# MoE item loop: destination rows and source tokens of an item computed by one pair of matmuls, with the destination kept in SBUF until its store

A Trainium2 kernel in raw Bass, reviewed for correctness before it was run.

## The reference

~~~python
import jax, jax.numpy as jnp
from jax import lax
import numpy as np
D_MODEL = 1024
BATCH = 1
SEQ = 256
DEPTH = 2
CHUNK = 64
PLE_DIM = 256
EPS = 1e-6
N_EVEN = (DEPTH + 1) // 2
N_ODD = DEPTH // 2
MIX_WIDTH = D_MODEL
A_HEADS = 8
A_HEAD_DIM = MIX_WIDTH // 2 // A_HEADS
A_WIDTH = A_HEADS * A_HEAD_DIM
GMLP_BLOCK = 128
B_WIDTH = MIX_WIDTH - A_WIDTH
CONV_W = 3
AB_IN = 2 * A_WIDTH + 3 * B_WIDTH
C_HEAD_DIM = 128
C_HEADS = D_MODEL // C_HEAD_DIM
C_WIDTH = C_HEADS * C_HEAD_DIM
D_FF = ((8 * D_MODEL // 3 + 127) // 128) * 128
N_EXPERTS = 8
TOP_K = 2
E_FF = 7 * D_MODEL // 2
kernel_name = "hybrid_gmlp_shortconv_hgrn2_moe_trunk"
def rms_norm(x, g):
    xf = x.astype(jnp.float32)
    y = xf * lax.rsqrt(jnp.mean(xf * xf, axis=-1, keepdims=True) + EPS)
    return (y * g.astype(jnp.float32)).astype(x.dtype)
def layer_norm(x, g, b):
    xf = x.astype(jnp.float32)
    mu = jnp.mean(xf, axis=-1, keepdims=True)
    xc = xf - mu
    y = xc * lax.rsqrt(jnp.mean(xc * xc, axis=-1, keepdims=True) + EPS)
    return (y * g.astype(jnp.float32) + b.astype(jnp.float32)).astype(x.dtype)
def swiglu(h, w_gu, w_down):
    gate, up = jnp.split(h @ w_gu, 2, axis=-1)
    return (jax.nn.silu(gate) * up) @ w_down
def gmlp_spatial_gate(u, v, ln_g, ln_b, w_s, b_s):
    bsz, s, _ = u.shape
    nb = s // GMLP_BLOCK
    v = v.reshape(bsz, s, A_HEADS, A_HEAD_DIM)
    v = layer_norm(v, ln_g.reshape(A_HEADS, A_HEAD_DIM), ln_b.reshape(A_HEADS, A_HEAD_DIM))
    v = v.reshape(bsz, nb, GMLP_BLOCK, A_HEADS, A_HEAD_DIM)
    chunk_id = jnp.arange(GMLP_BLOCK) // CHUNK
    mask = chunk_id[None, :] <= chunk_id[:, None]
    w = jnp.where(mask[None], w_s, 0)
    f = jnp.einsum('hij,bnjhd->bnihd', w, v) + b_s.T[:, :, None]
    return u * f.reshape(bsz, s, A_WIDTH)
def causal_depthwise_conv(x, w):
    return lax.conv_general_dilated(
        x, w[:, None, :], window_strides=(1,), padding=[(CONV_W - 1, 0)],
        dimension_numbers=('NWC', 'WIO', 'NWC'), feature_group_count=x.shape[-1])
def mixer_ab(h, w_in, a_ln_g, a_ln_b, a_ws, a_bs, b_conv, w_out):
    z = h @ w_in
    u, v, xb, cg, bg = jnp.split(
        z, [A_WIDTH, 2 * A_WIDTH, 2 * A_WIDTH + B_WIDTH, 2 * A_WIDTH + 2 * B_WIDTH], axis=-1)
    ya = gmlp_spatial_gate(jax.nn.gelu(u), jax.nn.gelu(v), a_ln_g, a_ln_b, a_ws, a_bs)
    yb = bg * causal_depthwise_conv(cg * xb, b_conv)
    return jnp.concatenate([ya, yb], axis=-1) @ w_out
def hgrn2(h, w_in, lb, o_norm_g, w_out):
    bsz, s, _ = h.shape
    n = s // CHUNK
    q, f, i, g = jnp.split(h @ w_in, 4, axis=-1)
    forget = lb + (1.0 - lb) * jax.nn.sigmoid(f.astype(jnp.float32))
    log_f = jnp.log(forget)
    k = 1.0 - forget
    q = jax.nn.silu(q.astype(jnp.float32))
    i = i.astype(jnp.float32)
    def to_chunks(t):
        return t.reshape(bsz, n, CHUNK, C_HEADS, C_HEAD_DIM).transpose(1, 0, 3, 2, 4)
    causal = jnp.tril(jnp.ones((CHUNK, CHUNK), dtype=bool))
    def step(state, inp):
        qc, kc, ic, lfc = inp
        b = jnp.cumsum(lfc, axis=2)
        o_inter = jnp.einsum('bhtk,bhkv->bhtv', qc * jnp.exp(b), state)
        diff = b[:, :, :, None, :] - b[:, :, None, :, :]
        decay = jnp.exp(jnp.where(causal[:, :, None], diff, -jnp.inf))
        attn = jnp.einsum('bhtk,bhsk,bhtsk->bhts', qc, kc, decay)
        o = o_inter + jnp.einsum('bhts,bhsv->bhtv', attn, ic)
        b_last = b[:, :, -1:, :]
        k_dec = kc * jnp.exp(b_last - b)
        new_state = jnp.exp(b_last[:, :, 0, :])[..., None] * state + \
            jnp.einsum('bhsk,bhsv->bhkv', k_dec, ic)
        return new_state, o
    state0 = jnp.zeros((bsz, C_HEADS, C_HEAD_DIM, C_HEAD_DIM), jnp.float32)
    _, o = lax.scan(step, state0, (to_chunks(q), to_chunks(k), to_chunks(i), to_chunks(log_f)))
    o = o.transpose(1, 0, 3, 2, 4).reshape(bsz, s, C_HEADS, C_HEAD_DIM).astype(h.dtype)
    o = rms_norm(o, o_norm_g.reshape(C_HEADS, C_HEAD_DIM)).reshape(bsz, s, C_WIDTH)
    return (o * jax.nn.silu(g)) @ w_out
def moe_swiglu(h, w_router, b_router, w_gu, w_down):
    logits = (h @ w_router).astype(jnp.float32) + b_router.astype(jnp.float32)
    top_logit, top_idx = lax.top_k(logits, TOP_K)
    top_w = jax.nn.softmax(top_logit, axis=-1)
    gates = jnp.sum(jax.nn.one_hot(top_idx, N_EXPERTS, dtype=jnp.float32) * top_w[..., None], axis=-2)
    gates = gates.astype(h.dtype)
    out = jnp.zeros_like(h)
    for e in range(N_EXPERTS):
        out = out + gates[..., e:e + 1] * swiglu(h, w_gu[e], w_down[e])
    return out
def setup_inputs(seed: int = 0) -> dict:
    key = jax.random.key(seed)
    ks = iter(jax.random.split(key, 32))
    f32 = jnp.float32
    def nrm(shape, scale):
        return jax.random.normal(next(ks), shape, f32) * scale
    return {
        "x": nrm((BATCH, SEQ, D_MODEL), 1.0),
        "p": nrm((DEPTH, BATCH, SEQ, PLE_DIM), 1.0),
        "norm_g": 1.0 + nrm((DEPTH, 4, D_MODEL), 0.1),
        "w_in_ab": nrm((N_EVEN, D_MODEL, AB_IN), D_MODEL ** -0.5),
        "a_ln_g": 1.0 + nrm((N_EVEN, A_WIDTH), 0.1),
        "a_ln_b": nrm((N_EVEN, A_WIDTH), 0.1),
        "a_ws": nrm((N_EVEN, A_HEADS, GMLP_BLOCK, GMLP_BLOCK), GMLP_BLOCK ** -0.5),
        "a_bs": 1.0 + nrm((N_EVEN, A_HEADS, GMLP_BLOCK), 0.1),
        "b_conv": nrm((N_EVEN, CONV_W, B_WIDTH), CONV_W ** -0.5),
        "w_out_ab": nrm((N_EVEN, MIX_WIDTH, D_MODEL), MIX_WIDTH ** -0.5),
        "ffn_w_gu": nrm((N_EVEN, D_MODEL, 2 * D_FF), D_MODEL ** -0.5),
        "ffn_w_down": nrm((N_EVEN, D_FF, D_MODEL), D_FF ** -0.5),
        "w_in_c": nrm((N_ODD, D_MODEL, 4 * C_WIDTH), D_MODEL ** -0.5),
        "lb_param": nrm((DEPTH, C_WIDTH), 0.5),
        "c_onorm_g": 1.0 + nrm((N_ODD, C_WIDTH), 0.1),
        "w_out_c": nrm((N_ODD, C_WIDTH, D_MODEL), C_WIDTH ** -0.5),
        "w_router": nrm((N_ODD, D_MODEL, N_EXPERTS), D_MODEL ** -0.5),
        "b_router": nrm((N_ODD, N_EXPERTS), 0.01),
        "e_w_gu": nrm((N_ODD, N_EXPERTS, D_MODEL, 2 * E_FF), D_MODEL ** -0.5),
        "e_w_down": nrm((N_ODD, N_EXPERTS, E_FF, D_MODEL), E_FF ** -0.5),
        "ple_w_proj": nrm((DEPTH, PLE_DIM, D_MODEL), PLE_DIM ** -0.5),
        "ple_w_gate": nrm((DEPTH, D_MODEL, D_MODEL), D_MODEL ** -0.5),
    }
def reference(x, p, norm_g, w_in_ab, a_ln_g, a_ln_b, a_ws, a_bs, b_conv, w_out_ab,
              ffn_w_gu, ffn_w_down, w_in_c, lb_param, c_onorm_g, w_out_c,
              w_router, b_router, e_w_gu, e_w_down, ple_w_proj, ple_w_gate):
    sm = jax.nn.softmax(lb_param.astype(jnp.float32), axis=0)
    lower_bounds = jnp.cumsum(sm, axis=0) - sm[0:1]
    for layer in range(DEPTH):
        j = layer // 2
        hn = rms_norm(x, norm_g[layer, 0])
        if layer % 2 == 0:
            mix = mixer_ab(hn, w_in_ab[j], a_ln_g[j], a_ln_b[j], a_ws[j], a_bs[j],
                           b_conv[j], w_out_ab[j])
        else:
            mix = hgrn2(hn, w_in_c[j], lower_bounds[layer], c_onorm_g[j], w_out_c[j])
        x = x + rms_norm(mix, norm_g[layer, 1])
        hn = rms_norm(x, norm_g[layer, 2])
        if layer % 2 == 0:
            ffn = swiglu(hn, ffn_w_gu[j], ffn_w_down[j])
        else:
            ffn = moe_swiglu(hn, w_router[j], b_router[j], e_w_gu[j], e_w_down[j])
        x = x + rms_norm(ffn, norm_g[layer, 3])
        gate = jax.nn.sigmoid(x @ ple_w_gate[layer])
        x = x + gate * (p[layer] @ ple_w_proj[layer])
    return x
_drawn_inputs = setup_inputs
def setup_inputs(seed=0):
    import zlib
    import numpy as np
    out = dict(_drawn_inputs(seed))
    spreads = {}
    factors = {}
    for name, (base, spread) in spreads.items():
        noise = np.random.default_rng([zlib.crc32(name.encode()), seed]).standard_normal(out[name].shape)
        drawn = base * np.exp(spread * noise) if base else spread * noise
        out[name] = __import__('jax').numpy.asarray(drawn.astype(out[name].dtype))
    for name, factor in factors.items():
        out[name] = (out[name] * factor).astype(out[name].dtype)
    return out
~~~

## The kernel before

This version passed the check below.

Parts that the change does not touch are left out, as marked.

~~~python
from contextlib import ExitStack
import concourse.bass as bass
from concourse import mybir
ALU = mybir.AluOpType
ACT = mybir.ActivationFunctionType
AXX = mybir.AxisListType.X
F32 = mybir.dt.float32
F32R = mybir.dt.float32r
BF16 = mybir.dt.bfloat16
I32 = mybir.dt.int32
U8 = mybir.dt.uint8
P = 128
RING = 6
RAW = 3
GW = 2048
HW = GW // 2
N = 512
EPS = 1e-6
V_N00, V_N02, V_N10, V_N12, V_LB0, V_LB1, V_ABS, V_CONV, V_ON, V_COLS = 0, 8, 16, 24, 32, 40, 48, 56, 68, 76
def trunk(nc, x_d, pT_d, columns_d, norm_g, w_in_ab, a_ln_g, a_ln_b, wsT_d, w_out_ab, ffn_w_gu,
          ffn_w_down, w_in_c, c_onorm_g, w_out_c, w_router, b_router, e_w_gu, e_w_down,
          ple_w_proj, ple_w_gate, out_d):
    _, SEQ, D = x_d.shape
    T = SEQ // P
    KT = D // P
    HK = KT // 2
    FF = ffn_w_down.shape[1]
    FB = FF // 256
    E = e_w_down.shape[1]
    EF = e_w_down.shape[2]
    EU = EF // N
    ITEM = 6 * EU
    XTRA = T * P * 2 // (P + 1)
    ITEMS = E + XTRA
    HEADS, HD = 8, 128
    AH, AD = wsT_d.shape[1], a_ln_g.shape[1] // wsT_d.shape[1]
    AW = AH * AD
    G_AB = 0
    G_OUT = G_AB + 2 * 5
    G_FFN = G_OUT + 4
    G_PLE0 = G_FFN + 3 * FB
    G_INC = G_PLE0 + 5
    G_OUTC = G_INC + 16
    G_MOE = G_OUTC + 4
    assert G_MOE % RING == 0 and ITEM % RING == 0 and G_MOE % RAW == 0
    with ExitStack() as ctx:
        def sb(name, shape, dt=F32):
            return ctx.enter_context(nc.sbuf_tensor(name, shape, dt))
        def sem(name):
            return ctx.enter_context(nc.semaphore(name))
# ... lines 51 to 60 left out
        SC = sb("SC", [P, 9 * 1024 + 8])
        ident = sb("ident", [P, P])
        ones = sb("ones", [P, P])
        before = sb("before", [P, P])
# ... lines 65 to 78 left out
        marks_cur = sb("marks_cur", [P, 4 + 2 * T])
        marks = marks_cur[:, 0:4]
        cur = marks_cur[:, 4:4 + 2 * T].rearrange("p (k t) -> p k t", k=2)
        PS = ctx.enter_context(nc.psum_tensor("PS", [P, 8, N], F32))
        def area(k, n=1):
# ... lines 84 to 114 left out
        fT = xn[:, :, :].rearrange("p t n -> p (t n)").rearrange("p (h s) -> p h s", h=HEADS)
        tot = area(6)
        oo = area(0, 2).rearrange("p (t n) -> p t n", t=T)
        osq = (junk[:, :].bitcast(F32), area(3))
        gg = xn
        acc = area(0, 2).rearrange("p (t n) -> p t n", t=T)
        yo = area(0)
        xg_rows = area(1)
        ROWS = 2 * SEQ
        ybuf = nc.dram_tensor("ybuf", [ROWS + P, D], F32).ap()
        xbuf = nc.dram_tensor("xbuf", [SEQ, D], F32).ap()
        spare = seg[:, :, :].rearrange("p k n -> p (k n)").bitcast(F32)
        row = spare[:, 0:T * (ITEMS + 2)].rearrange("p (t j) -> p t j", t=T)
        dst = spare[:, 64:65].bitcast(I32)
        origin = spare[:, 65:66].bitcast(I32)
        token = spare[:, 106:106 + T]
        by_rank = spare[:, 66:66 + 2 * T].rearrange("p (k t) -> p k t", k=2)
        itab = spare[0:1, 96:104].bitcast(I32)
        part_gate = spare[:, 72:72 + T * E]
        ye_hi, ye_lo = xT_hi[:, :, P:2 * P], xT_lo[:, :, P:2 * P]
        sel = SC[:, 4 * 1024:4 * 1024 + T * P].rearrange("p (t c) -> p t c", t=T)
        x_full = [sem(f"x_full{t}") for t in range(T)]
        raw_full = [(sem(f"raw_full{i}a"), sem(f"raw_full{i}b")) for i in range(RING)]
        hi_done, lo_done, used = sem("hi_done"), sem("lo_done"), sem("used")
        onorm_full = sem("onorm_full")
        gain_full, gain_free = sem("gain_full"), sem("gain_free")
        columns_full, router_full, ws_full, ln_full, p_full = (
            sem("columns_full"), sem("router_full"), sem("ws_full"), sem("ln_full"), sem("p_full"))
        consts, seg_in = sem("consts"), sem("seg_in")
        s_wsE, s_wr = sem("wsT_ready"), sem("wr_split")
        wr_scaled, total_done = sem("wr_scaled"), sem("total_done")
# ... lines 146 to 157 left out
        pT_act, pT_ready = sem("pT_act"), sem("pT_ready")
        gate_act = sem("gate_act")
        f_evac, q_evac, i_evac, g_evac = (
            sem("f_evac"), sem("q_evac"), sem("i_evac"), sem("g_evac"))
        fT_psum, fT_act, k_ready, qT_psum, qT_act = (
            sem("fT_psum"), sem("fT_act"), sem("k_ready"), sem("qT_psum"), sem("qT_act"))
        qk_ready, at_done, attn_ready, gate_half = sem("qk_ready"), sem("at_done"), sem("attn_ready"), sem("gate_half")
        o_done, o_sq, o_ready = sem("o_done"), sem("o_sq"), sem("o_ready")
        met = sem("met")
        exp_ask, exp_done = sem("exp_ask"), sem("exp_done")
        lg_done, lg_max, lg_exp, sel_cnt, cnt_done, table_ready = (
            sem("lg_done"), sem("lg_max"), sem("lg_exp"), sem("sel_cnt"), sem("cnt_done"), sem("table_ready"))
        sel_ready, tsel_psum, selT_ready = sem("sel_ready"), sem("tsel_psum"), sem("selT_ready")
        gat_done, xg_act, xg_ready = sem("gathered"), sem("xg_act"), sem("xg_ready")
        ye_act, ye_ready, sc_done, acc_done = sem("ye_act"), sem("ye_ready"), sem("scattered"), sem("acc_done")
        x_stored, src_psum, src_ready, x_rows = sem("x_stored"), sem("src_psum"), sem("src_ready"), sem("x_rows")
        rows_zero, rows_psum, dst_ready, y_evac, rows_written, y_loaded, y_seen = (
            sem("rows_zero"), sem("rows_psum"), sem("dst_ready"), sem("y_evac"), sem("rows_written"), sem("y_loaded"),
            sem("y_seen"))
        rank_ready, acc_scaled = sem("rank_ready"), sem("acc_scaled")
        dve_step, pool_step = sem("dve_step"), sem("pool_step")
        stored = sem("stored")
        more_raw = [area(k, 2) for k in (2, 5, 7)]
        def raw_slot(g):
            return g % RAW if g < G_MOE else g % RING
        def raw_part(g, s):
            k = raw_slot(g)
            return raw[:, k, s * HW:(s + 1) * HW] if k < RAW else more_raw[k - RAW][:, s * HW:(s + 1) * HW]
        def raw_count(g, turns):
            if g < G_MOE:
                return turns * (16 * RING // RAW) + 16 * (g // RAW + 1)
# ... lines 189 to 193 left out
        ROOT = D ** -0.5
# ... lines 195 to 207 left out
        def _(sp):
# ... lines 209 to 228 left out
            def load_gu(g, b, turns=0):
                for h in range(2):
                    load(g + h, ffn_w_gu[bass.ds(2 * b + h, 1), :, :].rearrange("g p n -> p (g n)"), turns)
            def load_down(g, b, turns=0):
                load(g, ffn_w_down[0][bass.ds(b * 256, 256), :].rearrange("(p r) n -> p (r n)", p=P), turns)
            load_gu(g, 0)
            with sp.Fori(0, (FB - 1) // 2) as it:
# ... lines 236 to 256 left out
            def unit_gu(g, e, u, turns, first=False):
                for q in range(4):
                    if first and q == RAW:
                        sp.wait_ge(o_ready, T)
                    src = e_w_gu[bass.ds(e, 1), bass.ds(u * 4 + q, 1), :, :]
                    load(g + q, src.rearrange("e g p n -> p (e g n)"), turns, first and q < RAW)
            def unit_down(g, e, u, turns):
                for j in range(2):
                    src = dn[bass.ds(e, 1), bass.ds(u * (N * D) + j * 256 * D, 256 * D)]
                    load(g + j, src.rearrange("e (p m) -> p (e m)", p=P), turns)
            def load_item(i, e, following):
# ... lines 268 to 282 left out
            with sp.If(last_item > E - 1):
                with sp.Fori(E - 1, last_item) as i:
                    e = sp.value_load(itab[0:1, bass.ds(i - (E - 2), 1)], min_val=0, max_val=E - 1)
                    following = sp.value_load(itab[0:1, bass.ds(i - (E - 3), 1)], min_val=0, max_val=E - 1)
                    load_item(i, e, following)
# ... lines 288 to 297 left out
        def _(pool):
# ... lines 299 to 309 left out
            pool.memset(zeros[:, :], 0.0).then_inc(consts, 1)
            pool.iota(iota_c[:, :].bitcast(I32), pattern=[[1, P]], base=0, channel_multiplier=0).then_inc(seg_in, 1)
            pool.iota(rt[:, 0:P].bitcast(I32), pattern=[[0, P]], base=0, channel_multiplier=1).then_inc(seg_in, 1)
            pool.wait_ge(lo_done, 2)
            pool.dma_start(wr[:, :, :], w_router).then_inc(router_full, 16)
# ... lines 315 to 334 left out
            pool.wait_ge(x_ready, x_count(3, T - 1, 1))
            pool.iota(dst, pattern=[[0, 1]], base=ROWS, channel_multiplier=1).then_inc(dst_ready, 1)
            pool.wait_ge(xn_ready, T)
            pool.dma_start(xbuf.rearrange("(t p) n -> p t n", p=P), xn[:, :, :]).then_inc(x_stored, 16)
            pool.wait_ge(rows_zero, 16)
            pool.wait_ge(x_stored, 16)
            pool.wait_ge(table_ready, 1)
            last_item = pool.value_load(itab[0:1, 0:1], min_val=E - 1, max_val=ITEMS - 1)
            def write_rows(i):
                pool.wait_ge(dst_ready, i + 1)
                pool.wait_ge(y_evac, i + 1)
                pool.sem_inc(y_seen, 1)
                pool.indirect_dma_start(ybuf[:, :], bass.IndirectOffsetOnAxis(ap=dst, axis=0), yo,
                                        None).then_inc(rows_written, 16)
            with pool.Fori(0, last_item) as i:
                pool.wait_ge(src_ready, i + 1)
                pool.wait_ge(gat_done, i * 2 + 2)
                pool.sem_inc(y_seen, 1)
                pool.indirect_dma_start(xg_rows, None, xbuf[:, :], bass.IndirectOffsetOnAxis(ap=origin, axis=0)).then_inc(x_rows, 16)
                write_rows(i)
            write_rows(last_item)
# ... lines 356 to 361 left out
        def _(pe):
# ... lines 363 to 367 left out
            OUT, OUT_FINAL = 4, 6
# ... lines 369 to 562 left out
            def level(n):
                pe.wait_ge(qk_ready, n + 1)
                for hd in range(HEADS):
                    for t in range(T):
# ... lines 567 to 577 left out
                        elif n == 6:
                            for m_ in range(2):
                                a = m_ * (P // 2)
                                c = (hd % 4 * T + t) * (P // 2) + m_ * 32
                                m = pe.matmul(PS[a:a + 32, level_bank(6) + hd // 4, c:c + 32],
                                              kT[:, hd, t * P + a:t * P + a + 32],
                                              qT[:, hd, t * P + a + 32:t * P + a + 64], start=True, stop=True,
                                              skip_group_check=True)
                        else:
                            w = 2 ** (n - 1)
                            c = (hd % 4 * T + t) * (P // 2)
                            m = pe.matmul(PS[:, level_bank(n) + hd // 4, c:c + P // 2].rearrange("p (m w) -> p m w", w=w),
                                          kT[:, hd, tok],
                                          qT[:, hd, tok].rearrange("p (m e w) -> p m e w", e=2, w=w)[:, :, 1, :],
                                          start=True, stop=True, skip_group_check=True)
                m.then_inc(at_done, 1)
            tile_by_tile([(G_INC + n, n // 2, n % 2, n % 2 == 0, n % 2 == 1) for n in range(4)], 3 * T,
# ... lines 595 to 626 left out
            def weigh_values(t):
                pe.wait_ge(attn_ready, t + 1)
                for hd in range(HEADS):
                    o = PS[:, o_bank(t) + hd // 4, (hd % 4) * P:(hd % 4 + 1) * P]
                    m = pe.matmul(o, attn[:, hd, t, :], iv[:, t, hd * HD:(hd + 1) * HD], start=True, stop=(t == 0),
                                  skip_group_check=True)
                    if t == 1:
                        m = pe.matmul(o, attx[:, hd, :], iv[:, 0, hd * HD:(hd + 1) * HD], start=False, stop=True,
                                      skip_group_check=True)
                m.then_inc(o_done, 1)
            pe.wait_ge(i_evac, 2)
# ... lines 638 to 640 left out
            for hd in range(HEADS):
                m = pe.matmul(PS[:, 6 + hd // 4, (hd % 4) * P:(hd % 4 + 1) * P], kT[:, hd, 0:P], qT[:, hd, P:SEQ],
                              start=True, stop=True, skip_group_check=True)
            m.then_inc(at_done, 1)
            seg(G_INC + 14, 1, 0, 0, True, False)
# ... lines 646 to 657 left out
            for t in range(T):
# ... lines 659 to 663 left out
                for k in range(KT):
# ... lines 665 to 667 left out
                    pe.matmul(PS[:, 0, o:o + 2 * E], xT_hi[:, k, tok], wr_split[:, k, :],
                              start=(k == 0), stop=False, skip_group_check=True)
                    m = pe.matmul(PS[:, 0, o:o + E], xT_lo[:, k, tok], wr_hi[:, k, :],
                                  start=False, stop=(k == KT - 1), skip_group_check=True)
            m.then_inc(lg_done, 1)
            warm(12)
            pe.wait_ge(sel_cnt, 1)
            chosen = rt[:, 0:2 * E].rearrange("p (t e) -> p t e", t=T)
            pe.matmul(PS[:, 1, 0:E], before[:, :], chosen[:, 0, :], start=True, stop=True, skip_group_check=True)
            pe.matmul(PS[:, 1, E:2 * E], before[:, :], chosen[:, 1, :], start=True, stop=False, skip_group_check=True)
            pe.matmul(PS[:, 1, E:2 * E], ones[:, :], chosen[:, 0, :], start=False, stop=True,
                      skip_group_check=True).then_inc(cnt_done, 1)
            pe.matmul(PS[:, 4, 0:E], ones[:, :], chosen[:, 0, :], start=True, stop=False, skip_group_check=True)
            pe.matmul(PS[:, 4, 0:E], ones[:, :], chosen[:, 1, :], start=False, stop=True,
                      skip_group_check=True).then_inc(total_done, 1)
            def gather(half):
                for k in range(HK * half, HK * (half + 1)):
                    for t in range(T):
                        m = pe.matmul(PS[:, 6 + half, (k % 4) * P:(k % 4 + 1) * P], xn[:, t, k * P:(k + 1) * P],
                                      sel[:, t, :], start=(t == 0), stop=(t == T - 1), skip_group_check=True)
                m.then_inc(gat_done, 1)
            def turn_sel():
                for t in range(T):
                    m = pe.transpose(PS[:, 3, t * P:(t + 1) * P], sel[:, t, :], ident[:, :])
                m.then_inc(tsel_psum, 1)
            def turn_src():
                for t in range(T):
                    m = pe.matmul(PS[:, 3, 1:2], sel[:, t, :], token[:, t:t + 1], start=(t == 0), stop=(t == T - 1),
                                  skip_group_check=True)
                m.then_inc(src_psum, 1)
            def turn_xg(n):
                pe.wait_ge(x_rows, n * 16)
                for k in range(KT):
                    m = pe.transpose(PS[:, 6 + k // HK, (k % HK) * P:(k % HK + 1) * P], xg_rows[:, k * P:(k + 1) * P], ident[:, :])
                    if k % HK == HK - 1:
                        m.then_inc(gat_done, 1)
            def turn_rows():
                pe.matmul(PS[:, 3, 0:1], ident[:, :], marks[:, 3:4], start=True, stop=False, skip_group_check=True)
                for t in range(T):
                    m = pe.matmul(PS[:, 3, 0:1], sel[:, t, :], cur[:, 1, t:t + 1], start=False, stop=(t == T - 1),
                                  skip_group_check=True)
                m.then_inc(rows_psum, 1)
            def unit_gu(g, turns, tokens=None, sides=(0, 1)):
                for side in sides:
                    for h in range(2):
                        if tokens is not None and side == 0:
                            pe.wait_ge(xg_ready, tokens + (h - 1))
                        for j in range(HK):
                            if j % 2 == 0:
                                pe.wait_ge(lo_done, turns * 2 * RING + (2 * (g + 2 * side + h) + j // 2 + 1))
                            r = slice(j * N, (j + 1) * N)
                            s = (g + 2 * side + h) % RING
                            m = split_matmul(PS[:, side, :], xT_hi[:, HK * h + j, 0:P], xT_lo[:, HK * h + j, 0:P],
                                             w_hi[:, s, r], w_lo[:, s, r], h == 0 and j == 0, h == 1 and j == HK - 1)
                            if j % 2:
                                m.then_inc(used, 1)
            def unit_turn(n):
                pe.wait_ge(h_ready, n)
                hv = hh.rearrange("p (j q r) -> p j r q", j=2, r=2)
                for j in range(2):
                    for r in range(2):
                        c = (j * 2 + r) * P
                        m = pe.transpose(PS[:, 2, c:c + P], hv[:, j, r, :], ident[:, :])
                m.then_inc(hT_psum, 1)
            def unit_down(g, n, last, turns, first=False):
# ... lines 733 to 750 left out
                    w = slice(r * D + c * N, r * D + (c + 1) * N)
                    s = (g + j) % RING
                    m = split_matmul(PS[:, 4 + c, :], hT_hi[:, a], hT_lo[:, a], w_hi[:, s, w], w_lo[:, s, w],
                                     False, j == 1 and r == 1)
                    if c == 1:
                        m.then_inc(used, 1)
                    elif j == 1 and r == 1:
                        m.then_inc(y_half, 1)
            def item(i, last):
                unit_turn(i * EU + (FB + 1))
                unit_gu(G_MOE + 4, i * EU, None, (0,))
                if last:
                    turn_sel()
                else:
                    pe.wait_ge(sel_ready, i + 2)
                    turn_src()
                unit_gu(G_MOE + 4, i * EU, None, (1,))
                pe.wait_ge(y_evac, i + 1)
                unit_down(G_MOE + 8, i * EU + (FB + 1), False, i * EU, True)
                unit_turn(i * EU + (FB + 2))
                def unit(u):
                    unit_gu(G_MOE + 4, i * EU + u)
                    unit_down(G_MOE + 8, i * EU + u + (FB + 1), False, i * EU + u)
                    unit_turn(i * EU + u + (FB + 2))
                with pe.Fori(1, EU - 2) as u:
                    unit(u)
                if not last:
                    turn_xg(i + 1)
                unit(EU - 2)
                if last:
                    pe.wait_ge(pT_ready, 2)
                    proj_half(1, G_MOE, 0, i * EU + EU, (0, 2))
                    pe.wait_ge(selT_ready, 1)
                    last_down(G_MOE + ITEM - 2, i * EU + (FB + EU), i * EU)
                else:
                    pe.wait_ge(dst_ready, i + 2)
                    turn_rows()
                    unit_gu(G_MOE + ITEM - 2, i * EU, i * 2 + 4)
                    unit_down(G_MOE + ITEM + 2, i * EU + (FB + EU), True, i * EU)
            warm(6)
            pe.wait_ge(xn_ready, T)
            pe.wait_ge(sel_ready, 1)
            gather(0)
            gather(1)
            pe.wait_ge(cur_step, 1)
            turn_rows()
            warm(1)
            unit_gu(G_MOE, 0, 2)
            pe.wait_ge(table_ready, 1)
            last_item = pe.value_load(itab[0:1, 0:1], min_val=E - 1, max_val=ITEMS - 1)
            with pe.Fori(0, last_item) as i:
                item(i, False)
            item(last_item, True)
            for t, c in ((0, 0), (0, 1), (1, 0), (1, 1)):
                if t == 0:
                    pe.wait_ge(ye_ready, c + 1)
                o, q = PS[:, (4, 1)[t] + c, :], slice(HK * c, HK * (c + 1))
                pe.matmul(o, selT[:, t, :], ye_hi[:, q, :], start=True, stop=False, skip_group_check=True)
                pe.matmul(o, selT[:, t, :], ye_lo[:, q, :], start=False, stop=True,
                          skip_group_check=True).then_inc(sc_done, 1)
            proj_half(1, G_MOE, 1, last_item * EU + EU, (0, 2))
            turn_x(4, 0, True)
# ... lines 813 to 819 left out
        def _(act):
# ... lines 821 to 855 left out
            def square_half(t, c):
                act.wait_ge(x_ready, x_count(3, t, c))
                act.activation(junk[:, t * D + c * N:t * D + (c + 1) * N], x[:, t, c * N:(c + 1) * N], ACT.Square, scale=ROOT,
                               accum_out=ss[:, 2 * c + t:2 * c + t + 1]).then_inc(ss_ready, 1)
            def by_tile(dst, src, func, n, signal):
                act.wait_ge(rstd_ready, T * n + T)
                for t in range(T):
                    m = act.activation(dst[:, t, :], src[:, t, :], func, scale=rstd(n, t))
                m.then_inc(signal, 1)
            act.wait_ge(columns_full, 16)
# ... lines 866 to 1144 left out
        def _(dve):
            count = [0]
            def emit(ins):
                count[0] += 1
                ins.then_inc(dve_step, 1)
# ... lines 1150 to 1268 left out
            AG = T * AH
# ... lines 1270 to 1289 left out
            step(dve.tensor_tensor(vc, vc, lng.unsqueeze(1).broadcast_to([P, T, AW]), ALU.mult))
            dve.tensor_tensor(vc, vc, lnb.unsqueeze(1).broadcast_to([P, T, AW]), ALU.add).then_inc(vn_ready, 1)
            los(10, 12)
            dve.wait_ge(cT_ready, 1)
# ... lines 1294 to 1432 left out
            for lv in range(1, 8):
# ... lines 1434 to 1438 left out
                shape = [P, blocks // 2, width]
                dve.tensor_tensor(q4[:, :, 1, :], q4[:, :, 1, :], pv[:, :, 0].unsqueeze(2).broadcast_to(shape), ALU.mult)
                step(dve.tensor_tensor(k4[:, :, 0, :], k4[:, :, 0, :], pv[:, :, 1].unsqueeze(2).broadcast_to(shape),
                                       ALU.mult))
                dve.sem_inc(qk_ready, 1)
# ... lines 1444 to 1452 left out
            def norm_o(t):
# ... lines 1454 to 1460 left out
                step(dve.tensor_tensor(ot, PS[:, o_bank(t):o_bank(t) + 2, :].rearrange("p b (h n) -> p (b h) n", n=HD),
                                       nr[:, 1, heads].unsqueeze(2).broadcast_to([P, HEADS, HD]), ALU.mult))
            def gate_o(t):
                dve.wait_ge(g_evac, 2 + t)
# ... lines 1465 to 1501 left out
            def by_row(v):
                return v.unsqueeze(2).broadcast_to([P, E, E])
            def by_col(v):
                return v.unsqueeze(1).broadcast_to([P, E, E])
            step(dve.tensor_tensor(later, by_col(iota_c[:, 0:E]), by_row(iota_c[:, 0:E]), ALU.is_lt))
            dve.wait_ge(lg_done, 1)
            tE = "p (t e) -> p t e"
            for t in range(T):
                o = 2 * E * t
                emit(dve.scalar_tensor_tensor(out=lg[:, t * E:(t + 1) * E], in0=PS[:, 0, o:o + E],
                                              scalar=rstd(3, t), in1=br[:, :], op0=ALU.mult, op1=ALU.add))
            settle()
            for t in range(T):
                o = 2 * E * t + E
                emit(dve.scalar_tensor_tensor(out=lg[:, t * E:(t + 1) * E], in0=PS[:, 0, o:o + E],
                                              scalar=rstd(3, t), in1=lg[:, t * E:(t + 1) * E], op0=ALU.mult,
                                              op1=ALU.add))
            settle()
            step(dve.tensor_reduce(mx, lg.rearrange(tE, t=T), AXX, ALU.max))
            step(dve.tensor_tensor(lm.rearrange(tE, t=T), lg.rearrange(tE, t=T), mx.unsqueeze(2).broadcast_to([P, T, E]),
                                   ALU.subtract))
            dve.sem_inc(lg_max, 1)
            l_row = lg.rearrange(tE, t=T).unsqueeze(3).broadcast_to([P, T, E, E])
            l_col = lg.rearrange(tE, t=T).unsqueeze(2).broadcast_to([P, T, E, E])
            dve.tensor_tensor(above, l_col, l_row, ALU.is_gt)
            step(dve.tensor_tensor(same, l_col, l_row, ALU.is_equal))
            step(dve.tensor_tensor(same, same, later.unsqueeze(1).broadcast_to([P, T, E, E]), ALU.mult))
            step(dve.tensor_tensor(above, above, same, ALU.add))
            step(dve.tensor_reduce(rank.rearrange(tE, t=T), above, AXX, ALU.add))
            step(dve.tensor_scalar(chosen, rank, 2.0, None, ALU.is_lt))
            dve.sem_inc(sel_cnt, 1)
            gates = rt[:, 320:320 + T * E]
            slot = rt[:, 96:96 + T * E]
            emit(dve.memset(tab[:, 0, :, :], -1.0))
            emit(dve.memset(tab[:, 1, :, :], 0.0))
            dve.wait_ge(cnt_done, 1)
            step(dve.scalar_tensor_tensor(out=slot, in0=PS[:, 1, 0:T * E], scalar=1.0, in1=chosen, op0=ALU.add, op1=ALU.mult))
            step(dve.tensor_scalar(slot, slot, -1.0, None, ALU.add))
            for t in range(T):
                m = dve.tensor_scalar(sel[:, t, :], iota_c[:, :], slot[:, t * E:t * E + 1], None, ALU.is_equal)
            m.then_inc(sel_ready, 1)
            over, place = (rt[:, 336 + k * E:336 + (k + 1) * E] for k in range(2))
            dve.wait_ge(total_done, 1)
            step(dve.tensor_scalar(over, PS[:, 4, 0:E], float(P), None, ALU.is_gt))
            lo(74)
            emit(dve.tensor_copy(tab[:, 0, :, 1:E + 1], slot.rearrange(tE, t=T)))
            emit(dve.tensor_scalar(token[:, 0:1], marks[:, 0:1], 0.0, None, ALU.add))
            emit(dve.tensor_scalar(token[:, 1:2], marks[:, 0:1], float(P), None, ALU.add))
            rows = row[:, :, 1:E + 1]
            step(dve.scalar_tensor_tensor(out=rows, in0=rank.rearrange(tE, t=T), scalar=float(SEQ),
                                          in1=slot.rearrange(tE, t=T), op0=ALU.mult, op1=ALU.subtract))
            step(dve.tensor_tensor(rows, rows, marks[:, 1:1 + T].unsqueeze(2).broadcast_to([P, T, E]), ALU.add))
            def select(col):
                dve.tensor_copy(cur[:, 1, :].unsqueeze(2), row[:, :, bass.ds(col, 1)])
                dve.tensor_copy(cur[:, 0, :].unsqueeze(2), tab[:, 0, :, bass.ds(col, 1)]).then_inc(cur_step, 1)
            def compare():
                for t in range(T):
                    m = dve.tensor_scalar(sel[:, t, :], iota_c[:, :], cur[:, 0, t:t + 1], None, ALU.is_equal)
                m.then_inc(sel_ready, 1)
            def xg(n):
                for b in range(2):
                    dve.wait_ge(xg_act, n * 2 + (b - 1))
                    for j in range(HK):
                        k = HK * b + j
                        m = dve.scalar_tensor_tensor(out=xT_lo[:, k, 0:P], in0=PS[:, 6 + b, j * P:(j + 1) * P],
                                                     scalar=vcol[:, V_N12 + k:V_N12 + k + 1],
                                                     in1=xT_hi[:, k, 0:P].bitcast(F32), op0=ALU.mult, op1=ALU.subtract)
                    m.then_inc(xg_ready, 1)
            select(1)
# ... lines 1571 to 1576 left out
            step(dve.reciprocal(mx, mx))
            step(dve.tensor_tensor(gates.rearrange(tE, t=T), ex.rearrange(tE, t=T), mx.unsqueeze(2).broadcast_to([P, T, E]),
                                   ALU.mult))
            step(dve.tensor_copy(tab[:, 1, :, 1:E + 1], gates.rearrange(tE, t=T)))
# ... lines 1581 to 1585 left out
            step(dve.tensor_tensor(pair, later, by_col(over), ALU.mult))
            emit(dve.tensor_reduce(place, pair, AXX, ALU.add))
            step(dve.tensor_reduce(head[:, 0:1], over, AXX, ALU.add))
            emit(dve.tensor_scalar(head[:, 0:1], head[:, 0:1], float(E - 1), None, ALU.add))
            emit(dve.memset(head[:, 1:2], float(E - 1)))
            step(dve.tensor_tensor(which, place.unsqueeze(1).broadcast_to([P, XTRA, E]),
                                   iota_c[:, 0:XTRA].unsqueeze(2).broadcast_to([P, XTRA, E]), ALU.is_equal))
            step(dve.tensor_tensor(which, which, over.unsqueeze(1).broadcast_to([P, XTRA, E]), ALU.mult))
            emit(dve.tensor_tensor(named, which, iota_c[:, 0:E].unsqueeze(1).broadcast_to([P, XTRA, E]), ALU.mult))
            further = row[:, :, E + 1:E + 1 + XTRA]
            for v, extra in ((slot.rearrange(tE, t=T), tab[:, 0, :, E + 1:E + 1 + XTRA]),
                             (gates.rearrange(tE, t=T), tab[:, 1, :, E + 1:E + 1 + XTRA]), (rows, further)):
                step(dve.tensor_tensor(moved, v.unsqueeze(1).broadcast_to(every),
                                       which.unsqueeze(2).broadcast_to(every), ALU.mult))
                step(dve.tensor_reduce(extra.rearrange("p t j -> p j t"), moved, AXX, ALU.add))
            emit(dve.tensor_scalar(further, further, float(P), None, ALU.add))
            emit(dve.tensor_reduce(head[:, 2:2 + XTRA], named, AXX, ALU.add))
            step(dve.tensor_scalar(tab[:, 0, :, E + 1:E + 1 + XTRA], tab[:, 0, :, E + 1:E + 1 + XTRA], -float(P), None, ALU.add))
            dve.tensor_copy(itab[0:1, 0:2 + XTRA], head[0:1, :]).then_inc(table_ready, 1)
            dve.wait_ge(table_ready, 1)
# ... lines 1606 to 1609 left out
            def rank_gates():
                dve.wait_ge(rows_psum, last_item + 1)
                dve.wait_ge(dst_ready, last_item + 1)
                emit(dve.tensor_copy(cur[:, 0, :].unsqueeze(2), tab[:, 1, :, bass.ds(last_item + 1, 1)]))
                step(dve.tensor_tensor(part_gate, gates, rank, ALU.mult))
                step(dve.tensor_reduce(by_rank[:, 1, :], part_gate.rearrange(tE, t=T), AXX, ALU.add))
                step(dve.tensor_tensor(part_gate, gates, part_gate, ALU.subtract))
                step(dve.tensor_reduce(by_rank[:, 0, :], part_gate.rearrange(tE, t=T), AXX, ALU.add))
                dve.sem_inc(rank_ready, 1)
            def add_rows():
                for t in range(T):
                    dve.wait_ge(acc_scaled, t + 1)
                    dve.scalar_tensor_tensor(out=acc[:, t, :], in0=xn[:, t, :], scalar=by_rank[:, 1, t:t + 1],
                                             in1=acc[:, t, :], op0=ALU.mult, op1=ALU.add).then_inc(acc_done, 1)
                dve.wait_ge(acc_done, T)
            def item(i, last):
                lo(G_MOE + 7, i * EU)
                hT(i * EU + (FB + 1), 2)
                lo(G_MOE + 8, i * EU)
                if not last:
                    dve.wait_ge(src_psum, i + 1)
                    dve.tensor_copy(origin, PS[:, 3, 1:2]).then_inc(src_ready, 1)
                lo(G_MOE + 9, i * EU)
                def unit(u, end):
                    for q in (10, 11, 12):
                        lo(G_MOE + q, i * EU + u)
                    unit_hidden(i * EU + u + (FB + 2))
                    if last and end is None:
                        pT(2)
                    if end:
                        xg(i + 2)
                        dve.wait_ge(rows_psum, i + 1)
                        dve.wait_ge(rows_written, i * 16 + 16)
                        dve.tensor_copy(dst, PS[:, 3, 0:1]).then_inc(dst_ready, 1)
                    lo(G_MOE + 13, i * EU + u)
                    lo(G_MOE + 14, i * EU + u)
                    hT(i * EU + u + (FB + 2), 2)
                    lo(G_MOE + 15, i * EU + u)
                if last:
                    rank_gates()
                with dve.Fori(0, EU - 2) as u:
                    unit(u, False)
                if last:
                    add_rows()
                unit(EU - 2, None if last else True)
                if not last:
                    for q in (4, 5, 6):
                        lo(G_MOE + ITEM + q, i * EU)
                    unit_hidden(i * EU + EU + (FB + 1))
            dve.wait_ge(used, 2 * (G_MOE + 4))
            unit_hidden(FB + 1)
            los(G_MOE + 5, G_MOE + 7)
            with dve.Fori(0, last_item) as i:
                dve.wait_ge(rows_psum, i + 1)
                select(i + 2)
                dve.wait_ge(cur_step, i + 2)
                compare()
                item(i, False)
            item(last_item, True)
            for c in range(2):
                dve.wait_ge(ye_act, c + 1)
                dve.tensor_tensor(ye_lo[:, HK * c:HK * (c + 1), :], PS[:, 4 + c, :].rearrange("p (k c) -> p k c", k=HK),
                                  ye_hi[:, HK * c:HK * (c + 1), :].bitcast(F32), ALU.subtract).then_inc(ye_ready, 1)
            def add_acc(t):
                for c in range(2):
                    dve.wait_ge(sc_done, 2 * t + c + 1)
                    part = acc[:, t, c * N:(c + 1) * N]
                    dve.scalar_tensor_tensor(out=part, in0=PS[:, (4, 1)[t] + c, :], scalar=cur[:, 0, t:t + 1], in1=part,
                                             op0=ALU.mult, op1=ALU.add).then_inc(acc_done, 1)
            def weigh_acc(t):
# ... lines 1680 to 1696 left out
_INS = ["x", "p", "norm_g", "w_in_ab", "a_ln_g", "a_ln_b", "a_ws", "a_bs", "b_conv", "w_out_ab", "ffn_w_gu",
        "ffn_w_down", "w_in_c", "lb_param", "c_onorm_g", "w_out_c", "w_router", "b_router", "e_w_gu", "e_w_down",
        "ple_w_proj", "ple_w_gate"]
_LAID_OUT = ["x", "pT", "columns", "norm_g", "w_in_ab", "a_ln_g", "a_ln_b", "a_wsT", "w_out_ab", "ffn_w_gu",
# ... lines 1701 to 1712 left out
def kernel(**inputs):
# ... lines 1714 to 1729 left out
    for name in _LAID_OUT:
        a = _np.ascontiguousarray(data[name])
        arrays[f"in_{name}"] = a
        args.append(nc.dram_tensor(f"in_{name}", a.shape, _mybir.dt.from_np(a.dtype), kind="ExternalInput").ap())
    out = nc.dram_tensor("out_0", inputs["x"].shape, _mybir.dt.float32, kind="ExternalOutput").ap()
# ... lines 1735 to 1738 left out
~~~

## The change

The change merges the two small index computations made per MoE item. `pick` holds, for each token, its output row and its token number side by side. One `turn_rows` per item multiplies `sel` by both columns into `PS[:, 3, 0:2]`, so `turn_src`, `src_psum`, the identity matmul and the tensor engine's late wait on `dst_ready` all go. The vector engine adds the row base `marks[:, 3:4]` when it moves the destination into `held`, and copies `held` to `dst` once the previous scatter has finished.

~~~diff
--- before.py
+++ after.py
@@ -126,9 +126,10 @@
         spare = seg[:, :, :].rearrange("p k n -> p (k n)").bitcast(F32)
         row = spare[:, 0:T * (ITEMS + 2)].rearrange("p (t j) -> p t j", t=T)
         dst = spare[:, 64:65].bitcast(I32)
         origin = spare[:, 65:66].bitcast(I32)
-        token = spare[:, 106:106 + T]
+        pick = spare[:, 108:108 + 2 * T].rearrange("p (t k) -> p t k", k=2)
+        held = spare[:, 116:117].bitcast(I32)
         by_rank = spare[:, 66:66 + 2 * T].rearrange("p (k t) -> p k t", k=2)
         itab = spare[0:1, 96:104].bitcast(I32)
         part_gate = spare[:, 72:72 + T * E]
         ye_hi, ye_lo = xT_hi[:, :, P:2 * P], xT_lo[:, :, P:2 * P]
@@ -169,9 +170,9 @@
             sem("lg_done"), sem("lg_max"), sem("lg_exp"), sem("sel_cnt"), sem("cnt_done"), sem("table_ready"))
         sel_ready, tsel_psum, selT_ready = sem("sel_ready"), sem("tsel_psum"), sem("selT_ready")
         gat_done, xg_act, xg_ready = sem("gathered"), sem("xg_act"), sem("xg_ready")
         ye_act, ye_ready, sc_done, acc_done = sem("ye_act"), sem("ye_ready"), sem("scattered"), sem("acc_done")
-        x_stored, src_psum, src_ready, x_rows = sem("x_stored"), sem("src_psum"), sem("src_ready"), sem("x_rows")
+        x_stored, src_ready, x_rows = sem("x_stored"), sem("src_ready"), sem("x_rows")
         rows_zero, rows_psum, dst_ready, y_evac, rows_written, y_loaded, y_seen = (
             sem("rows_zero"), sem("rows_psum"), sem("dst_ready"), sem("y_evac"), sem("rows_written"), sem("y_loaded"),
             sem("y_seen"))
         rank_ready, acc_scaled = sem("rank_ready"), sem("acc_scaled")
@@ -689,23 +690,17 @@
             def turn_sel():
                 for t in range(T):
                     m = pe.transpose(PS[:, 3, t * P:(t + 1) * P], sel[:, t, :], ident[:, :])
                 m.then_inc(tsel_psum, 1)
-            def turn_src():
-                for t in range(T):
-                    m = pe.matmul(PS[:, 3, 1:2], sel[:, t, :], token[:, t:t + 1], start=(t == 0), stop=(t == T - 1),
-                                  skip_group_check=True)
-                m.then_inc(src_psum, 1)
             def turn_xg(n):
                 pe.wait_ge(x_rows, n * 16)
                 for k in range(KT):
                     m = pe.transpose(PS[:, 6 + k // HK, (k % HK) * P:(k % HK + 1) * P], xg_rows[:, k * P:(k + 1) * P], ident[:, :])
                     if k % HK == HK - 1:
                         m.then_inc(gat_done, 1)
             def turn_rows():
-                pe.matmul(PS[:, 3, 0:1], ident[:, :], marks[:, 3:4], start=True, stop=False, skip_group_check=True)
                 for t in range(T):
-                    m = pe.matmul(PS[:, 3, 0:1], sel[:, t, :], cur[:, 1, t:t + 1], start=False, stop=(t == T - 1),
+                    m = pe.matmul(PS[:, 3, 0:2], sel[:, t, :], pick[:, t, :], start=(t == 0), stop=(t == T - 1),
                                   skip_group_check=True)
                 m.then_inc(rows_psum, 1)
             def unit_gu(g, turns, tokens=None, sides=(0, 1)):
                 for side in sides:
@@ -762,9 +757,9 @@
                 if last:
                     turn_sel()
                 else:
                     pe.wait_ge(sel_ready, i + 2)
-                    turn_src()
+                    turn_rows()
                 unit_gu(G_MOE + 4, i * EU, None, (1,))
                 pe.wait_ge(y_evac, i + 1)
                 unit_down(G_MOE + 8, i * EU + (FB + 1), False, i * EU, True)
                 unit_turn(i * EU + (FB + 2))
@@ -782,10 +777,8 @@
                     proj_half(1, G_MOE, 0, i * EU + EU, (0, 2))
                     pe.wait_ge(selT_ready, 1)
                     last_down(G_MOE + ITEM - 2, i * EU + (FB + EU), i * EU)
                 else:
-                    pe.wait_ge(dst_ready, i + 2)
-                    turn_rows()
                     unit_gu(G_MOE + ITEM - 2, i * EU, i * 2 + 4)
                     unit_down(G_MOE + ITEM + 2, i * EU + (FB + EU), True, i * EU)
             warm(6)
             pe.wait_ge(xn_ready, T)
@@ -1544,16 +1537,16 @@
             dve.wait_ge(total_done, 1)
             step(dve.tensor_scalar(over, PS[:, 4, 0:E], float(P), None, ALU.is_gt))
             lo(74)
             emit(dve.tensor_copy(tab[:, 0, :, 1:E + 1], slot.rearrange(tE, t=T)))
-            emit(dve.tensor_scalar(token[:, 0:1], marks[:, 0:1], 0.0, None, ALU.add))
-            emit(dve.tensor_scalar(token[:, 1:2], marks[:, 0:1], float(P), None, ALU.add))
+            emit(dve.tensor_scalar(pick[:, 0, 1:2], marks[:, 0:1], 0.0, None, ALU.add))
+            emit(dve.tensor_scalar(pick[:, 1, 1:2], marks[:, 0:1], float(P), None, ALU.add))
             rows = row[:, :, 1:E + 1]
             step(dve.scalar_tensor_tensor(out=rows, in0=rank.rearrange(tE, t=T), scalar=float(SEQ),
                                           in1=slot.rearrange(tE, t=T), op0=ALU.mult, op1=ALU.subtract))
             step(dve.tensor_tensor(rows, rows, marks[:, 1:1 + T].unsqueeze(2).broadcast_to([P, T, E]), ALU.add))
             def select(col):
-                dve.tensor_copy(cur[:, 1, :].unsqueeze(2), row[:, :, bass.ds(col, 1)])
+                dve.tensor_copy(pick[:, :, 0:1], row[:, :, bass.ds(col, 1)])
                 dve.tensor_copy(cur[:, 0, :].unsqueeze(2), tab[:, 0, :, bass.ds(col, 1)]).then_inc(cur_step, 1)
             def compare():
                 for t in range(T):
                     m = dve.tensor_scalar(sel[:, t, :], iota_c[:, :], cur[:, 0, t:t + 1], None, ALU.is_equal)
@@ -1626,9 +1619,9 @@
                 lo(G_MOE + 7, i * EU)
                 hT(i * EU + (FB + 1), 2)
                 lo(G_MOE + 8, i * EU)
                 if not last:
-                    dve.wait_ge(src_psum, i + 1)
+                    dve.wait_ge(rows_psum, i + 2)
                     dve.tensor_copy(origin, PS[:, 3, 1:2]).then_inc(src_ready, 1)
                 lo(G_MOE + 9, i * EU)
                 def unit(u, end):
                     for q in (10, 11, 12):
@@ -1637,11 +1630,10 @@
                     if last and end is None:
                         pT(2)
                     if end:
                         xg(i + 2)
-                        dve.wait_ge(rows_psum, i + 1)
                         dve.wait_ge(rows_written, i * 16 + 16)
-                        dve.tensor_copy(dst, PS[:, 3, 0:1]).then_inc(dst_ready, 1)
+                        dve.tensor_copy(dst, held).then_inc(dst_ready, 1)
                     lo(G_MOE + 13, i * EU + u)
                     lo(G_MOE + 14, i * EU + u)
                     hT(i * EU + u + (FB + 2), 2)
                     lo(G_MOE + 15, i * EU + u)
@@ -1660,8 +1652,9 @@
             unit_hidden(FB + 1)
             los(G_MOE + 5, G_MOE + 7)
             with dve.Fori(0, last_item) as i:
                 dve.wait_ge(rows_psum, i + 1)
+                emit(dve.tensor_scalar(held, PS[:, 3, 0:1], marks[:, 3:4], None, ALU.add))
                 select(i + 2)
                 dve.wait_ge(cur_step, i + 2)
                 compare()
                 item(i, False)
~~~

## The check

The check is the build for the chip, then a run in the instruction-level simulator with its race detector on. The run must end, and the outputs must be finite and agree with the reference within bounds. The ways it can end:

A. it passes
B. a data race: two accesses to the same memory (SBUF, PSUM or DRAM) that nothing orders, a PSUM bank conflict among them
C. a semaphore race: a wait that different increments can meet, or an increment or clear that is not ordered with a wait and can change what the wait sees
D. deadlock or hang: instructions wait on each other for ever, whether the build finds the cycle, the simulator stops, or the run times out
E. NaN or inf turns up in an output or on the way
F. wrong values: finite, but they differ from the reference by more than the check allows
G. a read of memory that was never written or still holds another tile's data, or an access out of bounds
H. the build refuses the kernel: no space, an operand or instruction that the hardware rules do not allow, or a check of the builder such as low-precision accumulation
I. the chip stops the program with an error

## The review, before the run

**Index arithmetic.** Previously the identity matmul put `marks[c,3]` into column 0. Now `tensor_scalar(held, PS[:, 3, 0:1], marks[:, 3:4], None, ALU.add)` adds it. The values are integers in fp32 converted to int32, so the result is the same. Column 1 is the token number, as `turn_src` gave it. Safe.

**Trips.** The prologue's `turn_rows` serves item 0 and sets `rows_psum` to 1. Trip i waits for i+1, stores item i's rows in `held`, then runs `select(i + 2)` for item i+1. The tensor engine waits for `sel_ready` i+2 and raises `rows_psum` to i+2, on which the `origin` copy waits. The total is last_item+1, which `rank_gates` expects. `dst` receives item i's rows after `rows_written` i*16+16, and `write_rows(i+1)` uses them. Counts agree.

**PSUM bank 3.** The `held` read precedes `compare`, hence `sel_ready` i+2, hence the next `turn_rows`. The `origin` read precedes the next trip's `sel_ready`. `turn_sel` in the last item comes after `turn_xg`, which waits on `x_rows`, and that follows `src_ready`. `warm(1)` finishes before the `held` read, because DVE first waits `used >= 2 * (G_MOE + 4)`. Safe.

**`pick` and `sel`.** Both are rewritten only after `rows_psum` i+1, when the matmuls have read them. The token columns are written and settled before `select(1)`. Safe.

**`origin`, `dst`, `held`.** The rewrite of `origin` is ordered through `x_rows`, `turn_xg` and the next `turn_rows`. `held` is written before the `cur_step` increment that DVE itself waits for, so its later read is ordered without any other signal.

**Space.** `row` uses columns 0–25, `by_rank` 66–69, `part_gate` 72–87, `itab` 96–103, `pick` 108–111 and `held` 116. None overlap. The width of `seg` is not shown; the old `token` already reached column 107.

**Removed `dst_ready` wait on the tensor engine.** Banks 0 and 1 are still guarded by `h_ready` in `unit_turn`, and the tokens by `xg_ready`. No cycle of waits appears.

**Least trusted: `emit` inside a runtime loop.** `emit` does `count[0] += 1` once, at build time, and attaches `then_inc(dve_step, 1)`. The new line `emit(dve.tensor_scalar(held, ...))` sits in `with dve.Fori(0, last_item)`. It therefore increments `dve_step` last_item times at run time while `count` grows by one.

The rest of the loop code that is shown uses no `emit`. `select`, `compare`, `origin` and `dst` signal on their own semaphores and wait with values that depend on i.

`last_item` is at least E-1 = 7, so after the loop `dve_step` runs at least 6 ahead of `count`. Next comes `item(last_item, True)` with `rank_gates`, which has one `emit` and four `step`s. `step` evidently waits for `dve_step` to reach `count`.

Let C be the count after the loop. The waits ask for C+2, C+3, C+4 and C+5, while the semaphore already stands at C+6 or more. All four pass at once, met by old increments from loop trips.

Then `tensor_reduce(by_rank[:, 1, :], part_gate...)` reads `part_gate` with nothing ordering it after `tensor_tensor(part_gate, gates, rank, ALU.mult)`. The rewrite of `part_gate` and the second reduce are equally exposed, as is any `step` in the omitted tail.

The Trainium skill's page "VectorE: DVE Perf Modes" says the drain between two vector instructions does not make a read of the earlier one's output safe without a semaphore. The kernel's consistent use of `step` and `settle` suggests the race detector holds it to the same rule. All increments come from one engine in order, so each wait is met by a definite but too early increment. That makes this a data race on `part_gate` rather than an ambiguous semaphore.

Passing would require the detector to accept program order on DVE, or the omitted `settle` to correct for loop trips. The visible `count` gives no sign of the latter.

Chances: A 0.13, B 0.73, C 0.06, D 0.01, E 0.01, F 0.02, G 0.01, H 0.02, I 0.01.

Forecast: B

## The result

The version failed with a data race.

~~~text
RaceCondition: Single-core race (core 0)
READ(seg) without proper synchronization with prior op WRITE(seg) which is DVE instruction #1420, but this READ is only synchronized with DVE instructions through #1411.
Prior Instruction I-7153 : DVE TensorTensor out=[dt.float32@seg_set+72:[[224, 128], [1, 16]]] in=[dt.float32@rt_set+320:[[384, 128], [1, 16]], dt.float32@rt_set+80:[[384, 128], [1, 16]]] op=AluOpType.mult  update:S[dve_step]++1
Current Instruction I-7155 : DVE TensorReduce wait:S[dve_step]>=280 out=[dt.float32@seg_set+68:[[224, 128], [1, 2]]] in=[dt.float32@seg_set+72:[[224, 128], [8, 2], [1, 8]]] op=AluOpType.add axis=AxisListType.X  update:S[dve_step]++1
~~~

## The repair

A later version passed the same check. Against the failing version:

~~~diff
--- before.py
+++ after.py
@@ -165,19 +165,19 @@
         qk_ready, at_done, attn_ready, gate_half = sem("qk_ready"), sem("at_done"), sem("attn_ready"), sem("gate_half")
         o_done, o_sq, o_ready = sem("o_done"), sem("o_sq"), sem("o_ready")
         met = sem("met")
         exp_ask, exp_done = sem("exp_ask"), sem("exp_done")
         lg_done, lg_max, lg_exp, sel_cnt, cnt_done, table_ready = (
             sem("lg_done"), sem("lg_max"), sem("lg_exp"), sem("sel_cnt"), sem("cnt_done"), sem("table_ready"))
         sel_ready, tsel_psum, selT_ready = sem("sel_ready"), sem("tsel_psum"), sem("selT_ready")
         gat_done, xg_act, xg_ready = sem("gathered"), sem("xg_act"), sem("xg_ready")
         ye_act, ye_ready, sc_done, acc_done = sem("ye_act"), sem("ye_ready"), sem("scattered"), sem("acc_done")
-        x_stored, src_ready, x_rows = sem("x_stored"), sem("src_ready"), sem("x_rows")
+        x_stored, src_ready, x_rows, rows_held = sem("x_stored"), sem("src_ready"), sem("x_rows"), sem("rows_held")
         rows_zero, rows_psum, dst_ready, y_evac, rows_written, y_loaded, y_seen = (
             sem("rows_zero"), sem("rows_psum"), sem("dst_ready"), sem("y_evac"), sem("rows_written"), sem("y_loaded"),
             sem("y_seen"))
         rank_ready, acc_scaled = sem("rank_ready"), sem("acc_scaled")
         dve_step, pool_step = sem("dve_step"), sem("pool_step")
         stored = sem("stored")
         more_raw = [area(k, 2) for k in (2, 5, 7)]
         def raw_slot(g):
             return g % RAW if g < G_MOE else g % RING
@@ -1625,18 +1625,19 @@
                 lo(G_MOE + 9, i * EU)
                 def unit(u, end):
                     for q in (10, 11, 12):
                         lo(G_MOE + q, i * EU + u)
                     unit_hidden(i * EU + u + (FB + 2))
                     if last and end is None:
                         pT(2)
                     if end:
                         xg(i + 2)
+                        dve.wait_ge(rows_held, i + 1)
                         dve.wait_ge(rows_written, i * 16 + 16)
                         dve.tensor_copy(dst, held).then_inc(dst_ready, 1)
                     lo(G_MOE + 13, i * EU + u)
                     lo(G_MOE + 14, i * EU + u)
                     hT(i * EU + u + (FB + 2), 2)
                     lo(G_MOE + 15, i * EU + u)
                 if last:
                     rank_gates()
                 with dve.Fori(0, EU - 2) as u:
@@ -1647,19 +1648,19 @@
                 if not last:
                     for q in (4, 5, 6):
                         lo(G_MOE + ITEM + q, i * EU)
                     unit_hidden(i * EU + EU + (FB + 1))
             dve.wait_ge(used, 2 * (G_MOE + 4))
             unit_hidden(FB + 1)
             los(G_MOE + 5, G_MOE + 7)
             with dve.Fori(0, last_item) as i:
                 dve.wait_ge(rows_psum, i + 1)
-                emit(dve.tensor_scalar(held, PS[:, 3, 0:1], marks[:, 3:4], None, ALU.add))
+                dve.tensor_scalar(held, PS[:, 3, 0:1], marks[:, 3:4], None, ALU.add).then_inc(rows_held, 1)
                 select(i + 2)
                 dve.wait_ge(cur_step, i + 2)
                 compare()
                 item(i, False)
             item(last_item, True)
             for c in range(2):
                 dve.wait_ge(ye_act, c + 1)
                 dve.tensor_tensor(ye_lo[:, HK * c:HK * (c + 1), :], PS[:, 4 + c, :].rearrange("p (k c) -> p k c", k=HK),
                                   ye_hi[:, HK * c:HK * (c + 1), :].bitcast(F32), ALU.subtract).then_inc(ye_ready, 1)
~~~

## Which parts matter

Each of these was run through the same check:

- only the part of the repair at lines 174 to 174 (from `x_stored, src_ready, x_rows = sem("x_stored"), sem("src_ready"), sem("`) of the failing version: failed with a data race, as before
- the repair without its part at lines 1634 to 1634 (from `dve.wait_ge(rows_written, i * 16 + 16)`) of the failing version: passed the check
- the repair without its part at lines 1656 to 1656 (from `emit(dve.tensor_scalar(held, PS[:, 3, 0:1], marks[:, 3:4], None, ALU.a`) of the failing version: deadlocked ("DeadlockException: Deadlock detected! / simulate(): machine quiescent with 18 timeline(s) still parked — deadlock: /   core 0 I-3795: parked on DeviceAcquire { device: Engine { engine: PE, component: WAIT_STAGE }, role: OTHER, parts: DeviceParts { mask: 65535, mode: 0 } }")

## Why

**The fault.** The new line `emit(dve.tensor_scalar(held, PS[:, 3, 0:1], marks[:, 3:4], None, ALU.add))` stands inside `with dve.Fori(0, last_item) as i:`. `emit` does two things. `count[0] += 1` runs once, when Python builds the loop body. `ins.then_inc(dve_step, 1)` becomes part of the instruction and acts on every trip. After the loop, `dve_step` is therefore ahead of `count` by last_item - 1. The table sets last_item to E - 1 plus the extra items, so it is at least 7 and the lead is at least 6.

**The arithmetic.** After the loop comes `item(last_item, True)`, which calls `rank_gates`. That function emits the copy into `cur[:, 0, :]` and then steps the multiply into `part_gate`. The message shows the following reduce with `wait:S[dve_step]>=280`. The multiply was thus meant to be increment 280, the copy 279, and the count after the loop 278.

At run time the semaphore already stands at 278 + 6 = 284 or more when `rank_gates` begins. The wait for 280 passes on increments made in the loop. So do the later waits of `rank_gates`, for 281, 282 and 283.

The addresses agree. I-7153 writes `seg_set+72`, which is `part_gate`. I-7155 reads `seg_set+72` and writes `seg_set+68`, which is `by_rank[:, 1, :]`. Nothing now orders this read after the multiply, and the detector reports it.

**The repair.** The part at line 1656 cures the fault. The instruction loses `emit` and increments `rows_held` instead. `dve_step` then receives as many increments as `count` records, and each step again waits for its own predecessor. This restores the ordering; it does not merely quiet the checker.

The runs of parts bear this out:
- Declaring `rows_held` alone (line 174) left the same race.
- The repair without the new wait at line 1634 passed. The check did not need `dve.wait_ge(rows_held, i + 1)`: the write of `held` comes before `select(i + 2)`, and DVE waits for that call's `cur_step` increment before it goes on.
- The repair without line 1656 deadlocked. In code order, DVE meets `dve.wait_ge(rows_held, i + 1)` in `unit(EU - 2, True)` of trip i = 0, and no instruction increments `rows_held`. DVE stops there and never reaches `rank_gates`. That run therefore says nothing about the race; the parked PE timeline in its message is one of 18.

The smallest change the evidence suggests is to write `dve.tensor_scalar(held, ...)` without `emit` and without a new semaphore (not run).

**Not settled.** The message says the read is ordered through #1411 and the write is #1420. Which instruction #1411 is, and which wait orders the read up to it, cannot be read from the printed code. The exact last_item of the run is not shown either. Whether steps after `rank_gates` also raced is open, since the tool names one pair.

## On a chip

It could do harm on a chip: the Trainium skill's page "VectorE: DVE Perf Modes" reports stale reads measured on trn2 when one vector instruction consumes the output of the one before it with no semaphore between. Here `by_rank`, which weighs the expert rows in `add_rows`, could come out wrong with no error. That rests on the page for similar instruction pairs and on the code; this exact pair was not run on a chip.

## The review in hindsight

The review named the fault and the right letter. What decided it was separating the build-time `count[0] += 1` from the run-time `then_inc(dve_step, 1)` and then counting: a lead of at least 6, set against waits of C+2 to C+5. With C = 278 these are 280 to 283, and the tool shows 280 on the reduce that the review had singled out.

Its argument that `held` was already ordered by the `cur_step` increment was also borne out, because the repair passed without the `rows_held` wait. Choosing B over C rested on all the increments coming from one engine in order, and the detector reported it that way. There is no real flaw to name; the body of `step` was left out, and the review marked its reading of it as an inference.

## What to carry to other kernels

When a helper keeps a build-time count of a semaphore's increments, check every call of it inside a run-time loop: the count grows once while the semaphore grows on every trip. Here the damage shows after the loop, where waits computed from the count are met early by old increments; by the same arithmetic, such a wait inside the loop could be met early from the second trip on. Inside such a loop, use a semaphore whose waits are written in the trip index, or an ordering that already exists. When a semaphore is added, make sure the instruction that increments it goes in with its wait, since a wait alone deadlocks.
